# A change to a kernel

A Trainium2 kernel in raw Bass. Each change is traced through the code before it is run; then its result is given, and at the end why.

## The inputs

From the reference program:

~~~python
D_MODEL = 1024
BATCH = 1
SEQ = 256
DEPTH = 2
GRID_W = 64
CTX_LEN = 256
N_MOD = 9
NA_HEADS = 8
HEAD_DIM = 64
NA_WIDTH = NA_HEADS * HEAD_DIM
NA_KH = 8
NA_KW = 16
POOL_GROUPS = 4
POOL_CH = 128
POOL_WIDTH = POOL_GROUPS * POOL_CH
POOL_WINDOWS = (2, 4, 8, 16)
MIX_WIDTH = NA_WIDTH + POOL_WIDTH
IN_WIDTH = 3 * NA_WIDTH + POOL_WIDTH
D_FF = 2816
ROPE_THETA = 10000.0
ROPE_PAIRS = HEAD_DIM // 4
RMS_EPS = 1e-6
NEG_INF = -1e30
DEPTH_2 = 4
CHUNK = 64
N_MIXERS = 3
N_GLA = (DEPTH_2 + 2) // 3
N_MLA = (DEPTH_2 + 1) // 3
N_CONV = DEPTH_2 // 3
ALPHA = (2 * DEPTH_2) ** 0.25
BETA = (8 * DEPTH_2) ** -0.25
LN_EPS = 1e-5
PLE_DIM = 256
D_FF_2 = 4 * D_MODEL
MAX_OFFSET = 4096
GLA_HEADS = 4
GLA_DK = D_MODEL // 2 // GLA_HEADS
GLA_DV = D_MODEL // GLA_HEADS
GLA_GATE_RANK = 16
GLA_TAU = 16.0
GLA_HK = GLA_HEADS * GLA_DK
GLA_HV = GLA_HEADS * GLA_DV
GLA_SPLITS = [GLA_HK, 2 * GLA_HK, 2 * GLA_HK + GLA_HV, 2 * GLA_HK + GLA_HV + D_MODEL]
MLA_HEADS = 8
MLA_NOPE = 128
def setup_inputs(seed=0):
    out = dict(first_inputs(seed))
    for name, value in second_inputs(seed + 1).items():
        if name != "x":
            out[name + "_2"] = value
    return out
def setup_inputs(seed=0):
    import zlib
    import numpy as np
    out = dict(_drawn_inputs(seed))
    spreads = {}
    factors = {'b_mod': 3.867,
     'na_rpb': 8.0,
     'pool_scale': 3.437,
     'gla_b_gate_2': 7.887,
     'gla_norm_g_2': 8.0,
     'mla_q_norm_2': 8.0,
     'mla_kv_norm_2': 8.0}
    for name, (base, spread) in spreads.items():
        noise = np.random.default_rng([zlib.crc32(name.encode()), seed]).standard_normal(out[name].shape)
        drawn = base * np.exp(spread * noise) if base else spread * noise
        out[name] = __import__('jax').numpy.asarray(drawn.astype(out[name].dtype))
    for name, factor in factors.items():
        out[name] = (out[name] * factor).astype(out[name].dtype)
    return out
~~~

## The kernel

This version passes the check below. Parts that the changes do not touch are left out, as marked.

~~~python
from contextlib import ExitStack
import numpy as np
import concourse.bass as bass
from concourse import mybir
F32 = mybir.dt.float32
F32R = mybir.dt.float32r
I32 = mybir.dt.int32
ALU = mybir.AluOpType
ACT = mybir.ActivationFunctionType
AX = mybir.AxisListType
P = 128
D = 1024
DK = D // P
T = 256
TT = 2 * T
# ... lines 16 to 18 left out
D_FF = 2816
FT = D_FF // P
GRID_W = 64
ROWS = T // GRID_W
NA_HEADS, HEAD_DIM, NA_KH, NA_KW = 8, 64, 8, 16
NA_WIDTH = NA_HEADS * HEAD_DIM
POOL_WINDOWS = (2, 4, 8, 16)
ROPE_PAIRS = HEAD_DIM // 4
NEG = -1e30
ALPHA = (2 * DEPTH_2) ** 0.25
CHUNK = 64
GLA_HEADS, GLA_DK, GLA_DV, GLA_RANK, GLA_TAU = 4, 128, 256, 16, 16.0
# ... lines 31 to 34 left out
RAW, CUT = 4, 2
SC = 256
# ... lines 37 to 42 left out
        self.sem, self.n = sem, 0
# ... lines 44 to 49 left out
        self.a_ready = None
        self.x_ready = None
        self.rows = None
        self.lag = (0, 0)
        self.root = None
        self.turned, self.projected, self.project_slot, self.project_banks = 0, 0, 0, ()
# ... lines 56 to 84 left out
class Signals:
    def __init__(self, sems):
# ... lines 87 to 102 left out
        self.scored = Signal(sems["scored"])
# ... lines 104 to 106 left out
        self.inverted = Signal(sems["inverted"])
# ... lines 108 to 113 left out
def constants():
    c = {}
    tok = np.arange(T)
    inv = (10000.0 ** (-np.arange(ROPE_PAIRS) / ROPE_PAIRS)).astype(np.float32)
# ... lines 118 to 128 left out
    eye_row = np.eye(GRID_W, dtype=np.float32)[::-1]
    c["na_flip"] = np.kron(np.eye(P // GRID_W, dtype=np.float32), eye_row)
    col = np.arange(GRID_W)
    start = np.clip(col - NA_KW // 2, 0, GRID_W - NA_KW)
    valid = (col[None] >= start[:, None]) & (col[None] < start[:, None] + NA_KW)
    m = np.where(valid, 0.0, NEG).astype(np.float32)
    c["na_mask"] = np.concatenate([m, m], 0)
    def counts(length):
        t = np.arange(length)
        out = np.zeros((len(POOL_WINDOWS), length), np.float32)
        for g, w in enumerate(POOL_WINDOWS):
            out[g] = np.clip(t - w // 2 + w, 0, length) - np.clip(t - w // 2, 0, length)
        return np.broadcast_to((1.0 / out).astype(np.float32)[None], (P,) + out.shape).copy()
# ... lines 142 to 148 stand in the diff
    q, k = np.arange(T)[:, None] // CHUNK, np.arange(T)[None] // CHUNK
    m = np.where(k <= q, 0.0, NEG).astype(np.float32)
    c["mla_mask"] = m.reshape(2, P, T).transpose(1, 0, 2).copy()
    half = MLA_ROPE // 2
    f = (10000.0 ** (-np.arange(half) * (2.0 / MLA_ROPE))).astype(np.float32)
    sign = np.where((np.arange(P) // half) % 2 == 0, -1.0, 1.0)
    c["mla_freq"] = np.stack([np.tile(f, P // half), sign.astype(np.float32)], 1).astype(np.float32)
    c["eye"] = np.eye(P, dtype=np.float32)
    c["mod_sum"] = np.tile(np.eye(P // 4, 2, dtype=np.float32), (4, 1))
    return c
VECTORS = (
    ("b_mod", DEPTH * N_MOD * DK), ("norm_g", DEPTH * 6 * DK), ("pool_scale", DEPTH * 4),
    ("gla_b_gate_2", 2 * GLA_HEADS), ("gla_norm_g_2", 2 * 2), ("mla_q_norm_2", 2), ("mla_kv_norm_2", 2),
    ("ln_g_2", DEPTH_2 * 2 * DK), ("ln_b_2", DEPTH_2 * 2 * DK), ("conv_w_2", 3 * DK), ("c", DK), ("c_ctx", DK),
)
COL = {}
# ... lines 165 to 167 left out
def build(nc, A, out, upto=99):
    with ExitStack() as ctx:
        def sb(name, shape, dt=F32, scope=ctx):
            return scope.enter_context(nc.sbuf_tensor(name, shape, dt))
# ... lines 172 to 179 left out
        a_hi = sb("a_hi", [P, DK, TT], F32R)
        a_lo = sb("a_lo", [P, DK, TT], F32R)
# ... lines 182 to 184 left out
        tmp_g = sb("tmp_g", [P, 2, TT])
        tmp_y = sb("tmp_y", [P, 2, TT])
        r_tmp = sb("r_tmp", [P, TT])
# ... lines 188 to 192 left out
        eye = sb("eye", [P, P])
        ones = sb("ones", [P, P])
# ... lines 195 to 198 left out
        stat = sb("stat", [P, 24])
        banks = ctx.enter_context(nc.psum_tensor("bank", [P, 8, 512], F32))
        bank = [banks[:, i, :] for i in range(8)]
# ... lines 202 to 218 left out
        with ExitStack() as h:
# ... lines 220 to 222 left out
            bias = sb("bias", [P, 2, NA_HEADS, T], F32, h)
            prob = sb("prob", [P, 2, 2, TT], F32, h)
            probT = sb("probT", [P, 2, 2, TT], F32, h)
        with ExitStack() as h:
            rows_in = sb("rows_in", [P, 4, P], F32, h)
            x_in = sb("x_in", [P, 2, 2, D], F32, h)
            zero_pad = sb("zero_pad", [P, 127], F32, h)
            m_first = sb("m_first", [P, 2 * FIRST_MODS, 4, SC], F32, h)
        with ExitStack() as h:
            qg = sb("qg", [P, GLA_HEADS, T], F32, h)
            kg = sb("kg", [P, GLA_HEADS, T], F32, h)
            v_g = sb("v_g", [P, 2, D], F32, h)
            L = sb("decay_sum", [P, GLA_HEADS, T], F32, h)
            e_l = sb("e_l", [P, GLA_HEADS, T], F32, h)
            e_end = sb("e_end", [P, GLA_HEADS, T], F32, h)
            e_pos = sb("e_pos", [P, GLA_HEADS, T], F32, h)
            e_neg = sb("e_neg", [P, GLA_HEADS, T], F32, h)
            q_low = sb("q_low", [P, GLA_HEADS, T], F32, h)
# ... lines 241 to 247 stand in the diff
            w_gate = sb("w_gate", [GLA_RANK, GLA_HEADS * P], F32, h)
# ... lines 249 to 256 stand in the diff
            qr = sb("qr", [P, 8, T], F32, h)
            qs = sb("qs", [P, 8, T], F32, h)
            kn = sb("kn", [P, 8, T], F32, h)
            v_m = sb("v_m", [P, 2, 8 * MLA_V], F32, h)
            kr = sb("kr", [P, 2, T], F32, h)
            c_in = sb("c_in", [P, 4, T], F32, h)
            cos_m = sb("cos_m", [P, T], F32, h)
            sin_m = sb("sin_m", [P, T], F32, h)
            mask_m = sb("mask_m", [P, 2, T], F32, h)
            prob_m = sb("prob_m", [P, 2, 2, T], F32, h)
# ... lines 267 to 289 left out
        def walk(who, e):
# ... lines 291 to 321 left out
            def load(n, i, step, src, kt=DK, width=SC, view=None):
                if not sp:
                    return
                dst = w_raw[:, n % RAW, 0:kt, 0:width] if view is None else view(w_raw[:, n % RAW, :, :])
# ... lines 326 to 331 left out
                e.dma_start(dst, s).then_inc(landed[n % RAW], 16)
            def cut(m, i=None, step=0, halves=(0, 1)):
                if total and m >= total[0]:
                    return
                for half in halves:
                    c = slice(half * P, half * P + P)
                    raw, hi, lo = w_raw[:, m % RAW, :, c], cut_slot(w_hi, m)[:, :, c], cut_slot(w_lo, m)[:, :, c]
                    if act:
# ... lines 340 to 343 left out
                        e.activation(hi, raw, ACT.Copy).then_inc(S.hi_ready.sem, 1)
                    if dve:
                        e.wait_ge(S.hi_ready.sem, val(2 * m + half + 1, i, 2 * step))
                        e.tensor_tensor(lo, raw, hi.bitcast(F32), ALU.subtract).then_inc(S.lo_ready.sem, 1)
# ... lines 348 to 386 left out
            def mod_rows(i, j, per):
# ... lines 388 to 408 left out
                if dve:
# ... lines 410 to 412 left out
                    e.tensor_copy(at.rows[:, j % 2, :], b).then_inc(S.mod_rows.sem, 1)
            def mod_turn(i, j, per):
# ... lines 415 to 423 left out
                if act:
                    e.wait_ge(S.mod_turned.sem, val(count + 1, i, per))
                    for m in range(2):
                        e.activation(part(mod[:], 2 * (t + m), i, 4 * per, 2), b[:, 2 * m:2 * m + 2], ACT.Identity,
                                     bias=part(cols[:], COL["b_mod"] + t + m, i, 2 * per, 1)).then_inc(S.mod_done.sem, 1)
# ... lines 429 to 448 left out
            def gemm(w, kgs, pairs, per, rhs, evict, by, mod_per=0, first_col=0, sums=None, between=None, after=None):
# ... lines 450 to 462 left out
                def body(i, start):
                    for p in range(start * per, (start + 1) * per):
                        n = at.slot + p * each
                        b = bank[2 * (p % 2):2 * (p % 2) + 2]
                        for g, (k0, kt) in enumerate(kgs):
                            if mod_per:
                                mod_rows(i, p * mod_per + g, per * mod_per)
                            col = first_col + p * SC
# ... lines 471 to 517 left out
            def gate_up(w, t0, pairs, n, mod_per):
# ... lines 519 to 529 left out
                def body(i, p0, per):
                    for p in range(p0, p0 + per):
                        first = ready if p == 0 and i is None else None
                        s = base.slot + p * each - 1
                        for half in range(2):
# ... lines 535 to 537 left out
                            col = half * D_FF + t0 * P + p * SC
                            load(s, i, step, lambda: wm[:, :, col:col + SC] if i is None
                                 else wm[:, :, bass.ds(e.snap(i * (per * SC) + col), SC)])
                            if pe:
                                by, b0 = (S.dve_evicted, base.d) if half else (S.act_evicted, base.a)
# ... lines 543 to 573 left out
            def to_z(n, add=False):
                def evict(i, p, per, used, b, ms):
                    for m in ms:
                        dst = part(z_f, (2 * p + m) * TT, i, 2 * per * TT, n)
# ... lines 578 to 584 left out
            def copy_to(flat, width, n, scale=1.0, func=ACT.Copy):
                def evict(i, p, per, used, b, ms):
                    if act:
                        for m in ms:
                            e.wait_ge(S.slot_used.sem, used(m))
                            e.activation(part(flat, (2 * p + m) * width, i, 2 * per * width, n), b[m][:, 0:n],
                                         func, scale=scale).then_inc(S.act_evicted.sem, 1)
# ... lines 592 to 628 left out
            def group_sums(dst, src, n, start, stop):
                w = n // 4
                for g in range(4):
                    mm = e.matmul(dst[32 * g:32 * g + 32, 0:w], ones[:, 0:32], src[:, g * w:g * w + w], start=start, stop=stop)
                mm.then_inc(S.pe.sem, 1)
            def spread(dst, small, n):
                w = n // 4
                for g in range(4):
                    mm = e.matmul(dst[:, g * w:g * w + w], picks[:, g, :], small[:, 0:w], start=True, stop=True)
                mm.then_inc(S.pe.sem, 1)
# ... lines 639 to 689 left out
            def inverse_root(n, scale, eps, to=7):
                small = r_tmp[:, 0:n // 4]
# ... lines 692 to 706 left out
            def vec(name, row, n=1):
                return cols[:, COL[name] + row:COL[name] + row + n]
# ... lines 709 to 728 left out
            def pre_norm(layer, g_row, chunk, n, summed=False):
# ... lines 730 to 739 left out
                scaled, done = {}, {}
# ... lines 741 to 804 left out
            def attention(pairs, keys, biased, bias, scores, values, p_buf, pt_buf, out_at, finish):
# ... lines 806 to 826 left out
                for t in range(U + 3):
                    if pe:
# ... lines 829 to 839 left out
                        if 0 <= t - 2 < U:
# ... lines 841 to 846 left out
                            for kb, m in order:
                                rows, col = out_at(q, m)
# ... lines 849 to 998 left out
            def rope_na():
                base_p, base_d = S.pe.n, S.dve.n
# ... lines 1001 to 1041 left out
            def pool_products(layer, n):
                base_p, base_a, base_d = S.pe.n, S.act.n, S.dve.n
                for g in range(4):
                    b = bank[6 + g % 2][:, 0:n]
                    scale = vec("pool_scale", layer * 4 + g)
# ... lines 1047 to 1063 left out
            def mix(layer, last):
# ... lines 1065 to 1090 left out
                base_p, base_d = S.pe.n, S.dve.n
# ... lines 1092 to 1136 left out
            def e_border():
                if not pool:
                    border()
# ... lines 1140 to 1142 left out
            def cut_x():
                done = {}
# ... lines 1145 to 1157 left out
            def product_norm(w, kgs, rhs, row):
# ... lines 1159 to 1171 left out
                far, root, quarter = bank[5][:, 0:T], bank[4][:, 0:T], T // 4
                mean_s, mean_2, small = (tmp_y[:, 1, T:T + quarter], tmp_y[:, 1, T + quarter:T + 2 * quarter], r_tmp[:, 0:quarter])
                summed, shifted, squared, powered = {}, {}, {}, {}
# ... lines 1175 to 1273 left out
                for p in range(4):
                    b = bank[2 * (p % 2):2 * (p % 2) + 2]
                    for g, (k0, kt) in enumerate(kgs):
# ... lines 1277 to 1295 left out
                        if p == 1 and g == 0:
                            if act:
                                e.wait_ge(S.pe.sem, S.pe.n)
                                e.activation(centre, centre_sum, ACT.Copy, scale=4.0).then_inc(S.act.sem, 1)
# ... lines 1300 to 1331 left out
                if act:
                    e.wait_ge(S.pe.sem, of_mean)
                    e.activation(mean_s, mean[:, 0:quarter], ACT.Copy).then_inc(S.act.sem, 1)
# ... lines 1335 to 1341 left out
                def centre_tile(k):
                    if dve:
                        e.tensor_tensor(tile(k), tile(k), far, ALU.subtract).then_inc(S.dve.sem, 1)
                    S.dve.n += 1
                    centred[k] = S.dve.n
                if dve:
# ... lines 1348 to 1351 left out
                    e.tensor_tensor(small, power[:, 0:quarter], mean_2, ALU.subtract).then_inc(S.dve.sem, 1)
                S.dve.n += 2
                if act:
                    e.wait_ge(S.dve.sem, S.dve.n)
                    e.activation(small, small, ACT.Sqrt, bias=stat[:, 1:2]).then_inc(S.act.sem, 1)
                S.act.n += 1
                if dve:
                    e.wait_ge(S.act.sem, S.act.n)
                    e.reciprocal(small, small).then_inc(S.dve.sem, 1)
# ... lines 1361 to 1365 left out
                rooted = S.pe.n
                centred, scaled, done = {}, {}, {}
# ... lines 1368 to 1372 left out
                if dve:
                    e.wait_ge(S.pe.sem, rooted)
                for k in range(DK + 1):
                    if k < DK:
# ... lines 1377 to 1381 left out
                        if act:
                            e.wait_ge(S.dve.sem, S.dve.n)
                            e.activation(a_hi[:, k, 0:T], tile(k), ACT.Identity, bias=vec("ln_b_2", row + k)).then_inc(S.act.sem, 1)
                            e.activation(xt[:, k, 0:T], tile(k), ACT.Identity, bias=vec("ln_b_2", row + k)).then_inc(S.act.sem, 1)
                        S.act.n += 2
                        scaled[k] = S.act.n - 1
                    if k:
                        m = k - 1
                        if dve:
                            e.wait_ge(S.act.sem, scaled[m])
                            e.scalar_tensor_tensor(out=a_lo[:, m, 0:T], in0=tile(m), scalar=vec("ln_b_2", row + m),
                                                   in1=a_hi[:, m, 0:T].bitcast(F32), op0=ALU.add, op1=ALU.subtract).then_inc(S.dve.sem, 1)
# ... lines 1394 to 1399 left out
            def mlp(i):
                base = Counts(a=S.act_evicted.n, d=S.dve_evicted.n, h=S.hidden_hi.n, l=S.hidden_lo.n)
                def squared_relu(i, p, per, used, b, ms):
                    if act:
                        for m in ms:
                            e.wait_ge(S.slot_used.sem, used(m))
                            e.wait_ge(S.dve_evicted.sem, val(base.d + 2 * p - 1 + m, i, 2 * per))
                            e.activation(tmp_g[:, m, 0:T], b[m][:, 0:T], ACT.Relu).then_inc(S.act_evicted.sem, 1)
                    if dve:
                        for m in ms:
# ... lines 1410 to 1412 left out
                            e.tensor_tensor(tmp_y[:, m, 0:T], tmp_g[:, m, 0:T], tmp_g[:, m, 0:T], ALU.mult).then_inc(S.dve_evicted.sem, 1)
# ... lines 1414 to 1420 left out
                    e.wait_ge(S.act.sem, S.act.n)
                    e.wait_ge(S.dve.sem, S.dve.n)
                product_norm(A["mlp_w2_2"][i], [(8 * g, 8) for g in range(4)],
                             lambda k: (h_hi_f[:, k * T:k * T + T], h_lo_f[:, k * T:k * T + T]), (i * 2 + 1) * DK)
            def wide_slot(src, kt, width, tiles, go_on=True, later=None):
                n = at.slot
                view = lambda t: t.rearrange("p k c -> p (k c)")[:, 0:kt * width].rearrange("p (k c) -> p k c", c=width)
                load(n, None, 0, lambda: src, view=view)
                if pe:
                    e.wait_ge(S.lo_ready.sem, 2 * n + 2)
# ... lines 1431 to 1440 stand in the diff
            p_in, p_hi, p_lo, pj = xt[:, 0:2, T:TT], a_hi[:, 0:2, T:TT], a_lo[:, 0:2, T:TT], xt[:, :, T:TT]
            def ple_load(i):
                if pool:
                    side_wait()
                    border()
                side_load(p_in, A["p_2"][i, 0].rearrange("(b p) d -> p b d", p=P))
            def ple_turn():
                base_p = S.pe.n
                for k in range(2):
# ... lines 1450 to 1458 left out
                    if act:
                        e.wait_ge(S.pe.sem, base_p + k + 1)
                        e.activation(p_hi[:, k, :], b, ACT.Copy).then_inc(S.act.sem, 1)
                    S.act.n += 1
                    if dve:
                        e.wait_ge(S.act.sem, S.act.n)
                        e.tensor_tensor(p_lo[:, k, :], b, p_hi[:, k, :].bitcast(F32), ALU.subtract).then_inc(S.dve.sem, 1)
# ... lines 1466 to 1468 left out
            def ple_project(i, order, later=None):
                at.project_slot, at.project_banks = at.slot, order
                if pe:
                    e.wait_ge(S.dve.sem, at.turned)
                wide_slot(matrix(A["ple_w_proj_2"][i]), 2, D,
                          [(bank[order[m // 2]][:, (m % 2) * T:(m % 2) * T + T],
                            lambda hi, lo, k, m=m: (hi[:, k, m * P:m * P + P], lo[:, k, m * P:m * P + P], p_hi[:, k, :], p_lo[:, k, :]))
                           for m in range(8)], False, later)
            def ple_keep():
                ahead(at.project_slot, None, 0)
                for j in range(4):
                    if act:
                        e.wait_ge(S.slot_used.sem, 2 * at.project_slot + 2)
                        e.activation(pj[:, 2 * j:2 * j + 2, :], bank[at.project_banks[j]][:, :].rearrange("p (m t) -> p m t", t=T),
                                     ACT.Copy).then_inc(S.act.sem, 1)
                S.act.n += 4
                at.projected = S.act.n
            def ple(i):
# ... lines 1487 to 1489 left out
                def gated(i, p, per, used, b, ms):
                    for m in ms:
                        if act:
                            e.wait_ge(S.slot_used.sem, used(m))
                            e.wait_ge(S.dve_evicted.sem, base.d + 2 * p - 1 + m)
                            e.activation(tmp_g[:, m, 0:T], b[m][:, 0:T], ACT.Sigmoid).then_inc(S.act_evicted.sem, 1)
                        if dve:
                            t = 2 * p + m
                            e.wait_ge(S.act_evicted.sem, base.a + t + 1)
                            e.tensor_tensor(tmp_y[:, m, 0:T], tmp_g[:, m, 0:T], pj[:, t, :], ALU.mult).then_inc(S.dve_evicted.sem, 1)
                            e.wait_ge(S.dve_evicted.sem, base.d + t + 1)
                            e.tensor_tensor(xt[:, t, 0:T], xt[:, t, 0:T], tmp_y[:, m, 0:T], ALU.add).then_inc(S.dve.sem, 1)
# ... lines 1502 to 1509 left out
            def a_from(src, made, used):
                base_a, base_d = S.act.n, S.dve.n
                for k in range(DK):
                    if act:
                        if k == 0:
                            e.wait_ge(S.slot_used.sem, 2 * used)
                        e.wait_ge(S.dve.sem, made(k))
                        e.activation(a_hi[:, k, 0:T], src(k), ACT.Copy).then_inc(S.act.sem, 1)
                    if dve:
                        e.wait_ge(S.act.sem, base_a + k + 1)
                        e.tensor_tensor(a_lo[:, k, 0:T], src(k), a_hi[:, k, 0:T].bitcast(F32), ALU.subtract).then_inc(S.dve.sem, 1)
                at.a_ready = {k: (S.dve, base_d + k + 1) for k in range(DK)}
                S.act.n += DK
                S.dve.n += DK
# ... lines 1524 to 1530 left out
            def gla(j, i):
# ... lines 1532 to 1542 left out
                def decays():
# ... lines 1544 to 1563 left out
                    if act:
                        e.wait_ge(S.pe.sem, S.pe.n)
                        for h in range(GLA_HEADS):
                            e.activation(e_l[:, h, :], bank[4 + h % 2][:, (h // 2) * T:(h // 2) * T + T], ACT.Identity,
                                         bias=vec("gla_b_gate_2", j * GLA_HEADS + h)).then_inc(S.act.sem, 1)
# ... lines 1569 to 1598 left out
                    one("dve", lambda: e.tensor_tensor(flat(e_pos), flat(kg), flat(e_pos), ALU.mult))
                    yield
                    one("dve", lambda: e.tensor_copy(g_end[:, :].unsqueeze(2), ch(e_l)[:, :, CHUNK - 1:CHUNK]))
                    one("dve", lambda: e.tensor_tensor(flat(e_l), flat(qg), flat(e_l), ALU.mult))
                    one("dve", lambda: e.tensor_tensor(flat(e_end), flat(kg), flat(e_end), ALU.mult))
                steps = decays()
                gemm(w, [(0, DK)], 2, 2, a_op(T), copy_to(flat(qg), T, T, GLA_DK ** -0.5), S.act_evicted, between=steps)
                ple_turn()
                gemm(w, [(0, DK)], 2, 2, a_op(T), copy_to(flat(kg), T, T), S.act_evicted, first_col=hk, between=steps)
                token_major(w, 2 * hk, 4, T, lambda t, s: v_g[:, t, s * SC:(s + 1) * SC], between=steps)
                gemm(w, [(0, DK)], 4, 4, a_op(T), copy_to(flat(r_gate), T, T, 1.0, ACT.Silu), S.act_evicted, first_col=2 * hk + D,
                     between=steps)
                for _ in steps:
# ... lines 1612 to 1722 stand in the diff
                return qg[:, t, :] if t < 4 else kg[:, t - 4, :]
            TWO_PI = (6.28125, 0.0019350051879882812, 3.019916050561733e-07)
            def mla_angles():
                if dve or act:
                    side_wait()
                one("dve", lambda: e.tensor_scalar(ang[:, 0, :], pos_i[:, :], freq[:, 0:1], None, ALU.mult))
                for dst, quarter in ((cos_m, 0.25), (sin_m, 0.0)):
                    r = ang[:, 1, :]
                    one("dve", lambda: e.tensor_scalar(r, ang[:, 0, :], 1.0 / (2 * np.pi), quarter, ALU.mult, ALU.add))
                    one("dve", lambda: e.tensor_copy(pos_i[:, :], r))
                    one("dve", lambda: e.scalar_tensor_tensor(out=r, in0=pos_i[:, :], scalar=-TWO_PI[0], in1=ang[:, 0, :], op0=ALU.mult, op1=ALU.add))
                    one("dve", lambda: e.scalar_tensor_tensor(out=r, in0=pos_i[:, :], scalar=-TWO_PI[1], in1=r, op0=ALU.mult, op1=ALU.add))
                    one("dve", lambda: e.scalar_tensor_tensor(out=r, in0=pos_i[:, :], scalar=-TWO_PI[2], in1=r, op0=ALU.mult, op1=ALU.add))
# ... lines 1736 to 1741 left out
            def mla(j, i):
# ... lines 1743 to 1760 left out
                if act:
                    e.wait_ge(S.slot_used.sem, 2 * at.slot)
                    e.activation(kr[64:128, 0, :], bank[4][64:128, 0:T], ACT.Copy).then_inc(S.act.sem, 1)
                    e.activation(kr[64:96, 1, :], bank[4][96:128, 0:T], ACT.Copy).then_inc(S.act.sem, 1)
                    e.activation(kr[96:128, 1, :], bank[4][64:96, 0:T], ACT.Copy).then_inc(S.act.sem, 1)
                S.act.n += 3
                e_border()
                for c, name in enumerate(("mla_q_norm_2", "mla_kv_norm_2")):
# ... lines 1769 to 1776 left out
                    for t in range(2):
# ... lines 1778 to 1782 left out
                        if act:
                            e.wait_ge(S.dve.sem, S.dve.n)
                            e.activation(a_hi[:, k, 0:T], c_in[:, k, :], ACT.Copy).then_inc(S.act.sem, 1)
                        S.act.n += 1
                        if dve:
                            e.wait_ge(S.act.sem, S.act.n)
                            e.tensor_tensor(a_lo[:, k, 0:T], c_in[:, k, :], a_hi[:, k, 0:T].bitcast(F32), ALU.subtract).then_inc(S.dve.sem, 1)
# ... lines 1790 to 1793 left out
                low = slice(64, 128)
# ... lines 1795 to 1803 left out
                for half in range(2):
                    tiles, b0 = [], 4 * half
# ... lines 1806 to 1811 left out
                    for h in range(4):
                        hh, b = half * 4 + h, bank[b0 + h]
                        if act:
                            e.wait_ge(S.slot_used.sem, 2 * at.slot)
                            e.activation(qn[:, hh, :], b[:, 0:T], ACT.Copy, scale=MLA_SCALE).then_inc(S.act.sem, 1)
                            e.activation(qr[64:128, hh, :], b[64:128, T:TT], ACT.Copy, scale=MLA_SCALE).then_inc(S.act.sem, 1)
                        if dve:
                            e.wait_ge(S.act.sem, S.act.n + 2)
                            e.tensor_scalar(qs[64:96, hh, :], b[96:128, T:TT], MLA_SCALE, None, ALU.mult).then_inc(S.dve.sem, 1)
                            e.tensor_scalar(qs[96:128, hh, :], b[64:96, T:TT], MLA_SCALE, None, ALU.mult).then_inc(S.dve.sem, 1)
# ... lines 1822 to 1827 left out
                for half in range(2):
                    b0 = 4 * half
# ... lines 1830 to 1839 left out
                    for x in range(2):
                        if act:
                            e.wait_ge(S.slot_used.sem, 2 * at.slot)
                            e.activation(kn[:, half * 4 + 2 * x:half * 4 + 2 * x + 2, :],
                                         bank[b0 + x][:, :].rearrange("p (m t) -> p m t", t=T), ACT.Copy).then_inc(S.act.sem, 1)
                    S.act.n += 2
                    for t in range(2):
                        if dve:
                            e.wait_ge(S.slot_used.sem, 2 * at.slot)
                            e.tensor_copy(v_m[:, t, half * 512:half * 512 + 512], bank[b0 + 2 + t][:, :]).then_inc(S.dve.sem, 1)
# ... lines 1850 to 1865 left out
            def conv(j, i):
# ... lines 1867 to 1883 left out
                base, out_of = S.dve.n, S.dve_evicted.n
                def taps():
                    for k in range(DK):
                        for tap in range(3):
                            x, f = cu[:, k, tap:tap + T], vec("conv_w_2", tap * DK + k)
                            if dve and tap == 0:
                                e.wait_ge(S.dve_evicted.sem, out_of + k + 1)
                                e.tensor_scalar(cc[:, k, :], x, f, None, ALU.mult).then_inc(S.dve.sem, 1)
                            elif dve:
                                e.wait_ge(S.dve.sem, base + 4 * k + tap)
                                e.scalar_tensor_tensor(out=cc[:, k, :], in0=x, scalar=f, in1=cc[:, k, :], op0=ALU.mult,
                                                       op1=ALU.add).then_inc(S.dve.sem, 1)
# ... lines 1896 to 1906 left out
            def finish():
                border()
                base_p, base_d = S.pe.n, S.dve.n
# ... lines 1910 to 1997 left out
~~~

## The check

Each version is built for the chip and then run in the instruction-level simulator with its race detector on. The run must end, and the outputs must be finite and agree with the reference within bounds. A version can fail by a data race, a semaphore race, a deadlock, NaN or inf, wrong values, a read of memory that it has not written, or a refusal by the build. The simulator fills memory that was never written with NaN and refuses most reads of bytes that still belong to an earlier tile. The race detector takes semaphore waits and drains, with what follows from them, as order. Queue order serves between TensorE's matmuls and transposes, except in the row-tile case below; on another engine it does not order a compute instruction's write after an earlier compute instruction's read, whatever the distance. It also counts as data races, when nothing orders them, two engines on one PSUM bank and 32-partition quadrant, reads included; two matmuls from different row tiles of one tiling mode into one bank and quadrant; and two Pool instructions in which different Q7 cores both read or both write the same 16 partitions, the cores being counted from each operand's start partition. A wait on an engine's compute instruction covers its earlier compute instructions. Most reads of SBUF or PSUM bytes last written under another tensor's name are refused, padding included.

## Change 1, to the kernel above

~~~diff
--- before.py
+++ after.py
@@ -142,7 +142,7 @@
     c["pool_row"], c["pool_ctx"] = counts(GRID_W), counts(T)
     s, t = np.arange(CHUNK)[:, None], np.arange(CHUNK)[None]
     low = (t >= s).astype(np.float32)
-    c["gla_low"], c["gla_up"] = np.concatenate([low, low]), np.concatenate([1 - low, 1 - low])
+    c["gla_low"], c["gla_up"] = (np.kron(np.eye(2, dtype=np.float32), m) for m in (low, 1 - low))
     first = np.ones((P, GLA_HEADS * T), np.float32)
     first[:, ::CHUNK] = 0.0
     c["gla_carry"] = first
@@ -241,7 +241,6 @@
             k_low = sb("k_low", [P, GLA_HEADS, T], F32, h)
             k_tok = sb("k_tok", [P, 2, GLA_HEADS, P], F32, h)
             state = sb("state", [P, GLA_HEADS, GLA_DV], F32, h)
-            sc_g = sb("sc_g", [P, 2, GLA_HEADS, CHUNK], F32, h)
             w_glr = sb("w_glr", [P, DK, GLA_RANK], F32, h)
             g_end = sb("g_end", [P, GLA_HEADS * 4], F32, h)
             g_rank = sb("g_rank", [GLA_RANK, T], F32, h)
@@ -249,8 +248,8 @@
         with ExitStack() as h:
             sb("region_h_2", [P, 16 * 1024], F32, h)
             r_gate = sb("r_gate", [P, DK, T], F32, h)
-            g_low = sb("g_low", [P, CHUNK], F32, h)
-            g_up = sb("g_up", [P, CHUNK], F32, h)
+            g_low = sb("g_low", [P, P], F32, h)
+            g_up = sb("g_up", [P, P], F32, h)
             g_carry = sb("g_carry", [P, GLA_HEADS * T], F32, h)
         with ExitStack() as h:
             qn = sb("qn", [P, 8, T], F32, h)
@@ -1431,10 +1430,12 @@
                     hi, lo = view(cut_slot(w_hi, n)), view(cut_slot(w_lo, n))
                     for j, (dst, ops) in enumerate(tiles):
                         if later and j == later[0]:
-                            e.wait_ge(later[1].sem, later[2])
+                            later[1]()
                         for k in range(kt):
                             mm = three(dst, *ops(hi, lo, k), k == 0, k == kt - 1)
                     mm.then_inc(S.slot_used.sem, 2)
+                elif later:
+                    later[1]()
                 if go_on:
                     ahead(n, None, 0)
                 at.slot += 1
@@ -1612,111 +1613,166 @@
                     pass
                 e_border()
                 fetch_table(ACT.Sqrt)
+                half_rows = lambda c: slice((c % 2) * CHUNK, (c % 2 + 1) * CHUNK)
+                head_part = lambda b0, h: bank[b0 + h // 2][:, (h % 2) * T:(h % 2) * T + T]
+                states = {1: state, 2: q_low, 3: k_low}
+                scores = L[:, :, :].rearrange("p h t -> p (h t)").rearrange("p (b h t) -> p b h t", b=2, h=GLA_HEADS)
+                four = lambda b: b.rearrange("p (h t) -> p h t", t=P)
+                mask = lambda m: m[:, :].unsqueeze(1).to_broadcast([P, GLA_HEADS, P])
                 if pe:
-                    for c in range(4):
-                        rows, tok = slice((c % 2) * CHUNK, (c % 2 + 1) * CHUNK), slice(c * CHUNK, (c + 1) * CHUNK)
-                        for h in range(GLA_HEADS):
-                            col = (c // 2 * GLA_HEADS + h) * CHUNK
-                            e.matmul(bank[6][rows, col:col + CHUNK], k_low[:, h, tok], q_low[:, h, tok], start=True, stop=True)
-                            mm = e.matmul(bank[7][rows, col:col + CHUNK], e_pos[:, h, tok], e_neg[:, h, tok], start=True, stop=True)
-                    mm.then_inc(S.pe.sem, 1)
                     for b in range(2):
                         for h in range(GLA_HEADS):
-                            mm = e.transpose(bank[4 + b][:, h * P:h * P + P], e_end[:, h, b * P:b * P + P], eye[:, :])
+                            mm = e.transpose(bank[2 + b][:, h * P:h * P + P], e_end[:, h, b * P:b * P + P], eye[:, :])
                     mm.then_inc(S.pe.sem, 1)
-                S.pe.n += 2
+                S.pe.n += 1
+                keys_turned = S.pe.n
+                if act:
+                    e.wait_ge(S.pe.sem, keys_turned)
+                    for b in range(2):
+                        e.activation(k_tok[:, b, :, :].rearrange("p h d -> p (h d)"), bank[2 + b][:, :], ACT.Copy).then_inc(S.act.sem, 1)
+                S.act.n += 2
+                keys_kept = S.act.n
+                scored = []
+                for b in range(2):
+                    tok = slice(b * P, b * P + P)
+                    if pe:
+                        for h in range(GLA_HEADS):
+                            e.matmul(bank[4 + b][:, h * P:h * P + P], k_low[:, h, tok], q_low[:, h, tok], start=True, stop=True)
+                            mm = e.matmul(bank[6 + b][:, h * P:h * P + P], e_pos[:, h, tok], e_neg[:, h, tok], start=True, stop=True)
+                        mm.then_inc(S.pe.sem, 1)
+                    S.pe.n += 1
+                    scored.append(S.pe.n)
+                masked = []
+                for b in range(2):
+                    other = four(tmp_g[:, b, :])
+                    if dve:
+                        e.wait_ge(S.pe.sem, scored[b])
+                        e.tensor_tensor(scores[:, b, :, :], four(bank[4 + b]), mask(g_low), ALU.mult).then_inc(S.dve.sem, 1)
+                        e.tensor_tensor(other, four(bank[6 + b]), mask(g_up), ALU.mult).then_inc(S.dve.sem, 1)
+                        e.wait_ge(S.dve.sem, S.dve.n + 2)
+                        e.tensor_tensor(scores[:, b, :, :], scores[:, b, :, :], other, ALU.add).then_inc(S.dve.sem, 1)
+                    S.dve.n += 3
+                    masked.append(S.dve.n)
+                def outer(c, dst):
+                    if pe:
+                        for h in range(GLA_HEADS):
+                            mm = e.matmul(dst(h), k_tok[half_rows(c), c // 2, h, :], v_g[half_rows(c), c // 2, h * GLA_DV:(h + 1) * GLA_DV],
+                                          start=True, stop=True)
+                        mm.then_inc(S.pe.sem, 1)
+                    S.pe.n += 1
+                    return S.pe.n
+                if pe:
+                    e.wait_ge(S.act.sem, keys_kept)
+                outer_0 = outer(0, lambda h: head_part(0, h))
+                outer_1 = outer(1, lambda h: head_part(2, h))
+                if act:
+                    e.wait_ge(S.pe.sem, outer_0)
+                    for x in range(2):
+                        e.activation(state[:, 2 * x:2 * x + 2, :].rearrange("p h t -> p (h t)"), bank[x][:, :], ACT.Copy).then_inc(S.act.sem, 1)
+                S.act.n += 2
+                state_1 = S.act.n
+                if pe:
+                    e.wait_ge(S.dve.sem, masked[0])
+                part_2 = lambda h: bank[4 + 2 * (h // 2)][:, (h % 2) * T:(h % 2) * T + T]
+                outer_2 = outer(2, part_2)
+                made = {}
+                for c, done, part_of in ((1, outer_1, lambda h: head_part(2, h)), (2, outer_2, part_2)):
+                    if dve:
+                        e.wait_ge(S.pe.sem, done)
+                        if c == 1:
+                            e.wait_ge(S.act.sem, state_1)
+                        else:
+                            e.wait_ge(S.dve.sem, made[2])
+                        for h in range(GLA_HEADS):
+                            e.scalar_tensor_tensor(out=states[c + 1][:, h, :], in0=states[c][:, h, :], scalar=g_end[:, h * 4 + c:h * 4 + c + 1],
+                                                   in1=part_of(h), op0=ALU.mult, op1=ALU.add).then_inc(S.dve.sem, 1)
+                    S.dve.n += GLA_HEADS
+                    made[c + 1] = S.dve.n
+                out_of = {}
+                for b in range(2):
+                    for h in range(GLA_HEADS):
+                        if pe:
+                            if b == 0 and h == 0:
+                                e.wait_ge(S.act.sem, state_1)
+                            if b == 0 and h == 2:
+                                e.wait_ge(S.dve.sem, made[2])
+                            if b == 1 and h == 0:
+                                e.wait_ge(S.dve.sem, made[3])
+                            for et in range(2):
+                                col = et * T + b * P
+                                e.matmul(bank[h][:, col:col + P], v_g[:, b, h * GLA_DV + et * P:h * GLA_DV + et * P + P],
+                                         scores[:, b, h, :], start=True, stop=False)
+                                for c in ((1,), (2, 3))[b]:
+                                    mm = e.matmul(bank[h][:, et * T + c * CHUNK:et * T + (c + 1) * CHUNK], states[c][:, h, et * P:et * P + P],
+                                                  e_l[:, h, c * CHUNK:(c + 1) * CHUNK], start=False, stop=c != 2)
+                            if b:
+                                mm.then_inc(S.pe.sem, 1)
+                        if b:
+                            S.pe.n += 1
+                            out_of[h] = S.pe.n
+                quarter = T // 4
+                squared, summed = {}, {}
+                for h in range(GLA_HEADS):
+                    if act:
+                        e.wait_ge(S.pe.sem, summed[h - 2] if h >= 2 else out_of[h])
+                        e.wait_ge(S.pe.sem, out_of[h])
+                        e.activation(tmp_g[:, h % 2, :], bank[h][:, :], ACT.Square).then_inc(S.act.sem, 1)
+                    S.act.n += 1
+                    squared[h] = S.act.n
+                    if pe:
+                        e.wait_ge(S.act.sem, squared[h])
+                        for et in range(2):
+                            group_sums(bank[6][:, h * quarter:h * quarter + quarter], tmp_g[:, h % 2, et * T:et * T + T], T, et == 0, et == 1)
+                    S.pe.n += 2
+                    summed[h] = S.pe.n
+                    for et in range(2):
+                        t = 2 * h + et
+                        if dve:
+                            e.wait_ge(S.act.sem, squared[h])
+                            e.scalar_tensor_tensor(out=qg_kg(t), in0=bank[h][:, et * T:et * T + T], scalar=vec("gla_norm_g_2", j * 2 + et),
+                                                   in1=r_gate[:, t, :], op0=ALU.mult, op1=ALU.mult).then_inc(S.dve.sem, 1)
+                    S.dve.n += 2
+                small = r_tmp[:, 0:GLA_HEADS * quarter]
                 if act:
                     e.wait_ge(S.pe.sem, S.pe.n)
-                    for b in range(2):
-                        e.activation(k_tok[:, b, :, :].rearrange("p h d -> p (h d)"), bank[4 + b][:, :], ACT.Copy).then_inc(S.act.sem, 1)
-                S.act.n += 2
-                sc_f = sc_g[:, :, :, :].rearrange("p a h t -> p (a h) t")
-                bk = lambda b: b[:, :].rearrange("p (a t) -> p a t", t=CHUNK)
-                mask = lambda m: m[:, :].unsqueeze(1).to_broadcast([P, 8, CHUNK])
-                tg = tmp_g[:, 0, :].rearrange("p (a t) -> p a t", t=CHUNK)
+                    e.activation(small, bank[6][:, 0:GLA_HEADS * quarter], ACT.Sqrt, bias=stat[:, 0:1], scale=D / GLA_DV).then_inc(S.act.sem, 1)
+                S.act.n += 1
                 if dve:
-                    e.wait_ge(S.pe.sem, S.pe.n - 1)
-                    e.tensor_tensor(sc_f, bk(bank[6]), mask(g_low), ALU.mult).then_inc(S.dve.sem, 1)
-                    e.tensor_tensor(tg, bk(bank[7]), mask(g_up), ALU.mult).then_inc(S.dve.sem, 1)
-                    e.wait_ge(S.dve.sem, S.dve.n + 2)
-                    e.tensor_tensor(sc_f, sc_f, tg, ALU.add).then_inc(S.dve.sem, 1)
-                S.dve.n += 3
-                for c in range(4):
-                    rows, tok = slice((c % 2) * CHUNK, (c % 2 + 1) * CHUNK), slice(c * CHUNK, (c + 1) * CHUNK)
-                    if pe:
-                        e.wait_ge(S.dve.sem, S.dve.n)
-                        e.wait_ge(S.act.sem, S.act.n)
-                        for h in range(GLA_HEADS):
-                            for et in range(2):
-                                dst = bank[h][:, et * T + c * CHUNK:et * T + (c + 1) * CHUNK]
-                                e.matmul(dst, v_g[rows, c // 2, h * GLA_DV + et * P:h * GLA_DV + et * P + P], sc_g[rows, c // 2, h, :],
-                                         start=True, stop=c == 0)
-                                if c:
-                                    e.matmul(dst, state[:, h, et * P:et * P + P], e_l[:, h, tok], start=False, stop=True)
-                            if c < 3:
-                                mm = e.matmul(bank[4 + h // 2][:, (h % 2) * T:(h % 2) * T + T], k_tok[rows, c // 2, h, :],
-                                              v_g[rows, c // 2, h * GLA_DV:(h + 1) * GLA_DV], start=True, stop=True)
-                        if c == 3:
-                            mm = e.matmul(bank[6][0:1, 0:1], eye[:, 0:1], eye[:, 0:1], start=True, stop=True)
-                        mm.then_inc(S.pe.sem, 1)
-                    S.pe.n += 1
-                    if c < 3:
-                        for h in range(GLA_HEADS):
-                            u = bank[4 + h // 2][:, (h % 2) * T:(h % 2) * T + T]
-                            if dve:
-                                e.wait_ge(S.pe.sem, S.pe.n)
-                                if c == 0:
-                                    e.tensor_copy(state[:, h, :], u).then_inc(S.dve.sem, 1)
-                                else:
-                                    e.scalar_tensor_tensor(out=state[:, h, :], in0=state[:, h, :], scalar=g_end[:, h * 4 + c:h * 4 + c + 1],
-                                                           in1=u, op0=ALU.mult, op1=ALU.add).then_inc(S.dve.sem, 1)
-                        S.dve.n += GLA_HEADS
-                e_border()
-                base_p, base_a = S.pe.n, S.act.n
-                for h in range(GLA_HEADS):
-                    if act:
-                        if h >= 2:
-                            e.wait_ge(S.pe.sem, base_p + h - 1)
-                        e.activation(tmp_g[:, h % 2, :], bank[h][:, :], ACT.Square).then_inc(S.act.sem, 1)
-                    if pe:
-                        e.wait_ge(S.act.sem, base_a + h + 1)
-                        for et in range(2):
-                            mm = e.matmul(bank[6 + h // 2][:, (h % 2) * T:(h % 2) * T + T], ones[:, :], tmp_g[:, h % 2, et * T:et * T + T],
-                                          start=et == 0, stop=et == 1)
-                        mm.then_inc(S.pe.sem, 1)
-                S.pe.n += GLA_HEADS
-                S.act.n += GLA_HEADS
-                if act:
-                    e.wait_ge(S.pe.sem, S.pe.n)
-                    for b in range(2):
-                        e.activation(flat(e_neg)[:, b * TT:b * TT + TT], bank[6 + b][:, :], ACT.Sqrt, bias=stat[:, 0:1],
-                                     scale=D / GLA_DV).then_inc(S.act.sem, 1)
-                S.act.n += 2
-                rooted = S.act.n
-                ple_project(i, (4, 5, 6, 7), (4, S.act, rooted))
-                gated = {}
-                for b in range(2):
-                    if dve:
-                        e.wait_ge(S.act.sem, rooted - 1 + b)
-                        inv = flat(e_neg)[:, b * TT:b * TT + TT]
-                        e.reciprocal(inv, inv).then_inc(S.dve.sem, 1)
-                        e.wait_ge(S.dve.sem, S.dve.n + 1)
-                    S.dve.n += 1
-                    base_d = S.dve.n
-                    for x in range(5):
-                        if dve and x < 4:
-                            t = 4 * b + x
-                            h, et = divmod(t, 2)
-                            e.scalar_tensor_tensor(out=qg_kg(t), in0=bank[h][:, et * T:et * T + T], scalar=vec("gla_norm_g_2", j * 2 + et),
-                                                   in1=e_neg[:, h, :], op0=ALU.mult, op1=ALU.mult).then_inc(S.dve.sem, 1)
-                        if dve and x:
-                            t = 4 * b + x - 1
-                            e.wait_ge(S.dve.sem, base_d + max(2 * x - 2, 1))
-                            e.tensor_tensor(qg_kg(t), qg_kg(t), r_gate[:, t, :], ALU.mult).then_inc(S.dve.sem, 1)
-                        if x:
-                            gated[4 * b + x - 1] = base_d + min(2 * x + 1, 8)
-                    S.dve.n += 8
-                a_from(qg_kg, lambda k: gated[k], at.project_slot)
+                    e.wait_ge(S.act.sem, S.act.n)
+                    e.reciprocal(small, small).then_inc(S.dve.sem, 1)
+                S.dve.n += 1
+                inverted, spread_to = S.dve.n, []
+                def spread_roots():
+                    for h in range(GLA_HEADS):
+                        if pe:
+                            if h == 0:
+                                e.wait_ge(S.dve.sem, inverted)
+                            spread(head_part(2, h), small[:, h * quarter:h * quarter + quarter], T)
+                        S.pe.n += 1
+                        spread_to.append(S.pe.n)
+                ple_project(i, (4, 5, 7, 6), (4, spread_roots))
+                base_a = S.act.n
+                scaled, done = {}, {}
+                for t in range(DK + 2):
+                    if t < DK:
+                        if dve:
+                            if t % 2 == 0:
+                                e.wait_ge(S.pe.sem, spread_to[t // 2])
+                            e.tensor_tensor(qg_kg(t), qg_kg(t), head_part(2, t // 2)[:, 0:T], ALU.mult).then_inc(S.dve.sem, 1)
+                        S.dve.n += 1
+                        if act:
+                            e.wait_ge(S.dve.sem, S.dve.n)
+                            e.activation(a_hi[:, t, 0:T], qg_kg(t), ACT.Copy).then_inc(S.act.sem, 1)
+                        S.act.n += 1
+                        scaled[t] = S.act.n
+                    if t >= 2:
+                        m = t - 2
+                        if dve:
+                            e.wait_ge(S.act.sem, scaled[m])
+                            e.tensor_tensor(a_lo[:, m, 0:T], qg_kg(m), a_hi[:, m, 0:T].bitcast(F32), ALU.subtract).then_inc(S.dve.sem, 1)
+                        S.dve.n += 1
+                        done[m] = (S.dve, S.dve.n)
+                at.a_ready = done
                 ple_keep()
                 out_product(A["gla_w_out_2"][j], i)
             def qg_kg(t):
~~~

### Trace

1. The hunks.
- `constants`: `gla_low`, `gla_up` become [128,128] block-diagonal masks.
- `sc_g` is removed from the GLA scope.
- `g_low`, `g_up` grow to [P,P], 256 bytes more per partition each.
- `wide_slot`: `later[1]` becomes a function, called on TensorE at tile `later[0]` and once on the other engines.
- `gla` tail: transposes to banks 2, 3; scores to banks 4 to 7, masked into `L` and `tmp_g`; outer products to banks 0 to 3, 4, 6; states in `state`, `q_low`, `k_low`; outputs in banks 0 to 3; `group_sums` into bank 6; `small` in `r_tmp`; `spread` into banks 2, 3; `a_from` and the inner `e_border()` are replaced by an inline loop. Semaphores: `S.pe`, `S.act`, `S.dve`.

2. Rule used for banks. The Trainium skill, "PSUM — Partial Sum Buffer", states that two engines on one bank and quadrant collide, reads against reads included, and that two row tiles writing one bank need software synchronisation.

3. First part, with p, a, d the counts at `e_border()`, whose body is left out.
- Transposes give pe = p+1; ScalarE waits for it, and its two copies give a+2 = `keys_kept`.
- Scores: b=0 writes banks 4, 6 (p+2); b=1 writes banks 5, 7 (p+3). VectorE waits for each, then for d+2 and d+5 before the adds; `masked` = [d+3, d+6].
- Shapes: `L` [P,4,256] viewed as [P,2,4,128]; `tmp_g[:, b, :]` holds 512 = 4×128. One PSUM input per VectorE instruction. `scores` is `L` under its own name, written before read.
- The block-diagonal masks zero the cross-chunk blocks, so a 128-row contraction equals the two old 64-row ones, provided those blocks are finite; their size depends on lines left out.

4. Outer products. TensorE waits for `keys_kept`, so banks 2, 3 have been read. `outer(0)` uses rows 0:64 into banks 0, 1 (p+4); `outer(1)` rows 64:128 into banks 2, 3 (p+5): different row tiles, different banks. `outer(2)` uses rows 0:64 into `bank[4 + 2 * (h // 2)]`, banks 4 and 6, after `masked[0]`, which covers both VectorE reads there (p+6). Had `part_2` touched 5 or 7 it would need `masked[1]`; it does not.

5. States. `state` is written by ScalarE from banks 0, 1 (a+4 = `state_1`). For c=1 VectorE waits for p+5 and a+4 and writes `q_low`; TensorE's reads of `q_low` ended at p+3, below p+5. `made[2]` = d+10. For c=2 it waits for p+6 and d+10 and writes `k_low`; `made[3]` = d+14. Shapes [P,4,256] match `GLA_DV`. The recurrence equals the old one, with `g_end` column h*4+c.

6. Output matmuls. Is `scores[:, 0]` ready? `masked[0]` was waited on already. Banks 0, 1 are freed by `state_1`; banks 2, 3 by `made[2]` at h=2; `scores[:, 1]` and `q_low`, `k_low` by `made[3]` at b=1. Banks 2, 3 were last written by the 64-row tile, and the chain p+5, d+10 orders that.
Accumulation: for b=0, et=0, `start=True` writes columns 0:128, then c=1 adds on 64:128. et=1 starts at 256:384 and clears the bank's bits after the et=0 group is complete; the data stays. For b=1, columns 128:256 are started, c=2 adds on 128:192, c=3 on 192:256; et=1 likewise at 384:512. Every add lands on bits just set. `out_of` = p+7..p+10.

7. Norm loop. h=0: ScalarE waits for p+7, reads bank 0, writes `tmp_g[:, 0]`; VectorE's read of it (d+3) is behind `made[3]` through TensorE. `squared` = a+5..a+8; `summed` = p+12, p+14, p+16, p+18, two increments per head, matching `S.pe.n += 2`. h=2 waits for `summed[0]` before reusing `tmp_g[:, 0]`; h=3 for `summed[1]`. VectorE reads `bank[h]` after `squared[h]`, so ScalarE has left that bank. `group_sums` into bank 6 follows d+14. Per head and quadrant, et=0 starts and et=1 adds on 64 columns before the next head starts; groups g sit in separate quadrants. The eight gating writes give d+15..d+22.

8. Root. ScalarE waits for p+18 and reads bank 6 columns 0:256, all partitions written; a+9. VectorE waits for it; `inverted` = d+23. `ones` is the operand of both old and new sums, so `scale=D / GLA_DV` carries over; `picks` is left out.

9. `ple_project(i, (4, 5, 7, 6), (4, spread_roots))`. Tiles 0 to 3 write banks 4, 5, last read at d+14 or before. At j=4 TensorE waits for d+23, which covers the gating reads of banks 2, 3 (d+19..d+22) and, through a+9, the squares and the Sqrt read of bank 6. `spread_to` = p+19..p+22: heads 0, 1 in bank 2, heads 2, 3 in bank 3. Tiles 4 to 7 then write banks 7, 6. The `elif later` branch keeps the counts equal on the other engines.

10. Does VectorE share a bank with a spread still running? `head_part(2, h)` is `bank[2 + h // 2]`, columns (h%2)*256 onward. Head 0 is bank 2, 0:256; head 1 is bank 2, 256:512. At t=0 the line `e.wait_ge(S.pe.sem, spread_to[t // 2])` waits for p+19 only, then `e.tensor_tensor(qg_kg(t), qg_kg(t), head_part(2, t // 2)[:, 0:T], ALU.mult)` reads bank 2 on all 128 partitions. The four matmuls of head 1 follow p+19 on TensorE with no wait and write `dst[:, g*w:g*w+w]` in bank 2, all quadrants; they signal at p+20. VectorE first waits for p+20 at t=2. So the reads at t=0 and t=1 are unordered with TensorE's writes in the same bank and quadrants. At t=4, 5 the wait is p+21 while head 3 (p+22) writes bank 3: the same gap. t=2, 3 and t=6, 7 are covered. Disjoint columns do not help under step 2. This is a bank conflict on every schedule as far as ordering goes.

11. Same-engine order. `qg_kg(t)` was written at d+15..d+22 and is read at t after a TensorE wait that follows d+23; covered. The gating writes to `qg`, `kg` follow the reads in `decays()`, which precede `e_border()`. `a_lo` waits for `scaled[m]`, behind the VectorE multiply.

12. The dropped wait of `a_from`, `S.slot_used` at `2 * used`. The projection reads `a_hi[:, 0:2, T:TT]`; the new writes go to columns 0:T, disjoint, and earlier `gemm` readers precede the border. `ple_keep` waits for `2 * at.project_slot + 2` before reading banks 4, 5, 7, 6 in the recorded order. `out_product` is left out.

13. Space: `sc_g` frees 2048 bytes in one scope, the masks add 512 in another; no total can be formed, and growth is small.

14. Weighing. No wait is unreachable, no refusal at build is apparent, and the values trace correctly. The one fault found is step 10, VectorE reading bank 2 while the spread of head 1 writes it, repeated on bank 3. It rests on printed lines only. The forecast is a data race.

Verdict before the run: it fails with a data race (chance of passing: 6 in 100).

### Result

The version failed with a data race.

~~~text
PsumBankConflict: PSUM bank conflict (core 0): DVE READ(bank) and the earlier PE WRITE(bank) both use PSUM bank 2, partitions 0-31, and nothing orders them: the earlier instruction is PE instruction #9936 and engine DVE is only synchronized with PE instructions through #9932.
Prior Instruction I-10352 :  PE Matmult out=[dt.float32@bank_set+1472:[[4096, 128], [1, 64]]] in=[dt.float32@r_tmp_set+64:[[512, 128], [1, 64]], dt.float32@picks_set+384:[[512, 128], [1, 128]]] start_tensor_calc=True stop_tensor_calc=True tile_size=(128, 128) tile_position=(0, 0)  update:S[pe]++1
Current Instruction I-27750 : DVE TensorTensor wait:S[pe]>=173 out=[dt.float32@qg_set:[[1024, 128], [1, 256]]] in=[dt.float32@qg_set:[[1024, 128], [1, 256]], dt.float32@bank_set+1024:[[4096, 128], [1, 256]]] op=AluOpType.mult  update:S[dve]++1
~~~

## Trying a fix

Step 10 found this fault: `S[pe]>=173` is head 0's signal, while #9936 is head 1's fourth spread matmul, at bank 2 column 448. Heads share banks in pairs, so VectorE must wait for each bank's second spread, in bank 3 too.

~~~diff
--- before.py
+++ after.py
@@ -1758,5 +1758,5 @@
                         if dve:
                             if t % 2 == 0:
-                                e.wait_ge(S.pe.sem, spread_to[t // 2])
+                                e.wait_ge(S.pe.sem, spread_to[t // 2 | 1])
                             e.tensor_tensor(qg_kg(t), qg_kg(t), head_part(2, t // 2)[:, 0:T], ALU.mult).then_inc(S.dve.sem, 1)
                         S.dve.n += 1
~~~

The index becomes 1 for t=0 and 2, and 3 for t=4 and 6, so every VectorE read of bank 2 or 3 follows both spreads there. Both signals come inside the projection, which waits for nothing VectorE does afterwards, so no deadlock arises. No count or allocation changes. The remaining risk is a second fault hidden behind the first, most likely in the left-out lines of `out_product` or `product_norm`; the printed orders hold. Chance of passing: 84 in 100.

The patched version passed the check.

The pass confirms the two new wait targets together, in banks 2 and 3; neither was run alone, and nothing was run on a chip. The patch cures the fault. The waits at t=2 and t=6 now repeat ones already passed. It gives up the overlap of a bank's first two multiplies with its second spread. Spreading each head into its own bank, 0 to 3, would likely keep that overlap, but `product_norm` first writes banks 0 and 1, and its first write of bank 1 would still have to be ordered after VectorE's read there at t=3; this is untested.

## Why change 1 failed

The deciding rule is the one in the Trainium skill, "PSUM — Partial Sum Buffer": two engines must not use one bank and quadrant at once, even at different addresses. Before the change this norm in `gla` spread nothing: `ones` put the sums on all partitions, ScalarE took them after a wait for all heads, and VectorE multiplied by roots in `e_neg`, in SBUF. A chip would be harmed wherever the two overlap: that page reports a collision error and mostly wrong data for the reader.

The trace in hindsight. Step 10 decided it and holds: it named both the pair in the message and the second gap, at t=4 and t=5, which no run showed as a separate failure. One side remark is false: step 3 says that the body of `e_border()` is left out, but its `if not pool:` and the call `border()` are printed, and it is `border` that is not shown. The forecast does not rest on that remark.

Steps 3, 8 and 12 rested on left-out lines: `border`, which `e_border()` calls, the size of the cross-chunk score blocks, `picks` and `out_product`. The patched version differs from the failing one only in one wait line, so those doubts, and the space question of step 13, are settled for the check. Nothing is settled for the chip.

To carry over. When several matmul results are packed into one PSUM bank and another engine reads them piece by piece, check that its wait covers the last TensorE write that can still be in flight in that bank and quadrant, not only the write of the columns it reads.
